# A change to a kernel

A Trainium2 kernel in raw Bass for eight cores. Each change is traced through the code before it is run; then its result is given, and at the end why.

## The inputs

From the reference program:

~~~python
D_MODEL = 1024
BATCH = 8
SEQ = 2048
DEPTH = 2
DEC_BATCH = 128
DEC_SEQ = 4
PAST_LEN = 16384
PAGE_SIZE = 128
EXPAND = 2
D_MIX = EXPAND * D_MODEL
D_A = D_MIX // 2
D_B = D_MIX - D_A
N_HEADS_A = 8
HEAD_DIM_A = D_A // N_HEADS_A
N_HEADS_B = 8
CONV_A_W = 31
CONV_B_W = 3
D_IN = 3 * D_A + 4 * D_B
RMS_EPS = 1e-6
LN_EPS = 1e-5
kernel_name = "hybrid_conformer_shortconv_decode_step"
def setup_inputs(seed: int = 0) -> dict:
    key = jax.random.key(seed)
    ks = jax.random.split(key, 14)
    f32 = jnp.float32
    x_prompt = jax.random.normal(ks[0], (BATCH, SEQ, D_MODEL), f32)
    x_sample = jax.random.normal(ks[1], (DEC_BATCH, DEC_SEQ, D_MODEL), f32)
    state_conv_a = 0.5 * jax.random.normal(ks[2], (DEPTH, DEC_BATCH, CONV_A_W - 1, D_A), f32)
    state_conv_b = 0.5 * jax.random.normal(ks[3], (DEPTH, DEC_BATCH, CONV_B_W - 1, D_B), f32)
    norm_g = 1.0 + 0.02 * jax.random.normal(ks[4], (DEPTH, D_MODEL), f32)
    w_in = jax.random.normal(ks[5], (DEPTH, D_MODEL, D_IN), f32) * D_MODEL ** -0.5
    conv_a_w = jax.random.normal(ks[6], (DEPTH, CONV_A_W, D_A), f32) * CONV_A_W ** -0.5
    conv_a_b = 0.01 * jax.random.normal(ks[7], (DEPTH, D_A), f32)
    ln_a_g = 1.0 + 0.02 * jax.random.normal(ks[8], (DEPTH, D_A), f32)
    ln_a_b = 0.01 * jax.random.normal(ks[9], (DEPTH, D_A), f32)
    conv_b_w = jax.random.normal(ks[10], (DEPTH, CONV_B_W, D_B), f32) * CONV_B_W ** -0.5
    w_out = jax.random.normal(ks[11], (DEPTH, D_MIX, D_MODEL), f32) * D_MIX ** -0.5
    final_g = 1.0 + 0.02 * jax.random.normal(ks[12], (D_MODEL,), f32)
    return {"x_prompt": x_prompt, "x_sample": x_sample,
            "state_conv_a": state_conv_a, "state_conv_b": state_conv_b,
            "norm_g": norm_g, "w_in": w_in, "conv_a_w": conv_a_w, "conv_a_b": conv_a_b,
            "ln_a_g": ln_a_g, "ln_a_b": ln_a_b, "conv_b_w": conv_b_w, "w_out": w_out,
            "final_g": final_g}
~~~

## The kernel

This version passes the check below. Parts that the changes do not touch are left out, as marked.

~~~python
from contextlib import ExitStack
import numpy as np
import concourse.bass as bass
import concourse.mybir as mybir
from concourse.bass_utils import run_bass_kernel_spmd
F32 = mybir.dt.float32
BF16 = mybir.dt.bfloat16
AF = mybir.ActivationFunctionType
ALU = mybir.AluOpType
N_CORES = 8
D = 1024
DEPTH = 2
SEQ = 2048
NS = 16
DS = 4
NSD = NS * DS
T = SEQ + NSD
KC = 8
WA = 31
WB = 3
RMS_EPS = 1e-6
LN_EPS = 1e-5
BLOCKS = [(0, 424), (424, 424), (848, 424), (1272, 424), (1696, 416)]
NB = len(BLOCKS)
BW = 424
NPL = SEQ - BLOCKS[-1][0]
NW = 10
HP = 16
HQ = NPL // 2
QN = SEQ // 2
UQ = HP + QN
UHN = (WA - 1) * NS
USW = NS * (WA - 1 + DS)
NM = 4
NT = 8
RW = BW + 4 * (NM - 1)
NR = 2
NSQ = 4
VHN = (WB - 1) * NS
VSW = NS * (WB - 1 + DS)
A, B = "A", "B"
class Rot:
    def __init__(self, ids):
        self.ids = list(ids)
        self.i = 0
    def next(self):
        v = self.ids[self.i % len(self.ids)]
        self.i += 1
        return v
def weight_order():
    order, at = [], {}
# ... lines 52 to 66 left out
W_ORDER, W_AT = weight_order()
# ... lines 68 to 80 left out
W_USER = weight_user()
def weight_slots():
    slot, before, n = [], [], 0
# ... lines 84 to 100 left out
W_SLOT, W_BEFORE = weight_slots()
W_COUNT = [W_SLOT[:i + 1].count(s) for i, s in enumerate(W_SLOT)]
def plan():
    out = []
    th, tt, d2, ac, rr, banks = Rot(range(2)), Rot(range(2)), Rot(range(2)), Rot(range(2)), Rot(range(3)), Rot(range(8))
    w = {"loaded": 0, "dead": 0}
    def add(what, *key, at=None):
        out.append((what, key, at))
    def wload(n, gate=None):
        for _ in range(n):
            i = w["loaded"]
            if i < len(W_ORDER) and (W_BEFORE[i] is None or W_BEFORE[i] < w["dead"]):
                add("wload", w["loaded"], at=gate)
                w["loaded"] += 1
    def wneed(i):
        wload(i - w["loaded"])
    def squares(n, b):
        for kp in range(4):
            add("sq", n, b, kp)
    def sums(n, b, bank):
        for kp in range(4):
            add("ss", n, b, kp, at=bank)
    def root(n, b):
        add("rr", n, b, at=rr.next())
    def stats(n, b, bank):
        squares(n, b)
        sums(n, b, bank)
        root(n, b)
    def apply(n, b, ks=range(KC)):
        for k in ks:
            add("ha", n, b, k)
    def final(b, ks, split=False):
        for k in ks:
            if split:
                add("fscale", b, k)
                add("fmul", b, k)
            else:
                add("fin", b, k)
            if k % 2:
                add("ystore", b, k // 2)
    def norm(n, b, ks):
        if n < DEPTH:
            apply(n, b, ks)
        else:
            final(b, ks)
    def conv(h, p, bk):
        for half in range(2):
            add("conv", h, p, half, at=bk[half])
        for half in range(2):
            add("cast", h, p, half, at=bk[half])
    bd = {}
    def mean(h, b, bank):
        add("mean", h, b, at=bank)
        add("d2", h, b, at=(bank, d2.next()))
        bd[h, b] = bank
    def var(h, b, bank):
        add("var", h, b, at=bank)
    def rstd(h, b, bank):
        add("rstd", h, b, at=(bank, 2 if b == NB - 1 else b % 2))
    tt_of = {}
    def norm_tt(h, b):
        tt_of[h, b] = tt.next()
        add("tt", h, b, at=(bd[h, b], tt_of[h, b]))
    def silu(h, b):
        add("silu", h, b, at=tt_of[h, b])
    def y(h, b):
        add("y", h, b, at=tt_of[h, b])
    th_of = {}
    def tanh(h, b, bank):
        th_of[h, b] = th.next()
        add("tanh", h, b, at=(bank, th_of[h, b]))
    def glu(h, b, bank):
        add("u", h, b, at=(bank, th_of[h, b]))
        add("copy", h, b)
# ... lines 175 to 239 left out
    def late_single(b, prev2):
        if b == 0 and prev2 is not None:
            norm_tt(prev2, 4)
            silu(prev2, 4)
    def out_block(o, b, next_bank, hook=None):
        for m in range(KC):
            bk = next_bank()
            add("out", o, b, m, at=bk)
            add("add", o, b, m, at=bk)
            if hook is not None:
                hook(m)
    def samples(h):
        j = h % 8
        w["dead"] += 3
        if j == 7:
            wload(1)
        add("samp", h, 0)
        wload(1 if j == 7 else 2)
        add("samp", h, 1)
        if j < 7:
            add("hista", h + 1)
    step_banks = ((2, 3, 1), (0, 2, 3), (1, 0, 2), (3, 1, 2), (0, 1, 0))
    def first_head():
        wneed(3)
        bk = [((0, 1, 2), (3, 4, 5))[b % 2] for b in range(NB - 1)]
        def gate(b):
            add("gate", 0, b, at=bk[b][0])
        def value_z(b):
            add("val", 0, b, at=bk[b][1])
            add("z", 0, b, at=bk[b][2])
        def evac(b):
            tanh(0, b, bk[b][0])
            glu(0, b, bk[b][1])
            add("sz", 0, b, at=bk[b][2])
        stats(0, 0, 6)
        add("cw_a", 0)
        add("cw_b")
        add("bias", at=7)
        add("cbias", at=7)
# ... lines 279 to 308 left out
        tanh(0, 4, sg)
        mean(0, 0, 6)
        add("val", 0, 4, at=sv)
        glu(0, 4, sv)
        mean(0, 1, 7)
        add("z", 0, 4, at=sz)
        add("sz", 0, 4, at=sz)
        var(0, 0, 4)
        var(0, 1, 5)
        rstd(0, 0, 4)
        rstd(0, 1, 5)
        add("prep", 1)
        samples(0)
    def a_step(h, b, cur, prev, prev2):
        l, j = divmod(h, 8)
        sg, sv, sz = step_banks[b]
        def extra(at):
# ... lines 326 to 335 left out
            if h == 8:
                if b == 0 and at == 2:
                    apply(1, 3, range(5))
                elif b == 0 and at == 3:
                    sums(1, 4, 6)
                    root(1, 4)
                elif b == 1 and at == 2:
                    apply(1, 3, range(5, KC))
# ... lines 344 to 357 left out
        pipe(2, b, cur, prev, prev2)
        extra(2)
        add("z", h, b, at=sz)
        add("sz", h, b, at=sz)
        pipe(3, b, cur, prev, prev2)
        extra(3)
        if b == NB - 1:
            samples(h)
        elif b == 2:
            wload((0, 2, 3, 3, 2, 3, 3, 3)[j], gate=("u", h, 2))
    pend = []
    def taps(h, b, acc):
        add("taps", h, b, at=acc)
    def flush():
        while pend:
            h, b = pend.pop(0)
            acc = ac.next()
            taps(h, b, acc)
            add("yb", h, b, at=acc)
    def b_step(h, b, first, mid=None, pre=None):
        l, j = divmod(h, 8)
        last = b == NB - 1
        prev = 8 * l + 7
        if first:
            bz, bg, bc, bh = ((2, 3, 0, 1), (0, 1, 2, 3), (0, 1, 2, 3), (2, 3, 0, 1), (0, 1, 2, 3))[b]
            pipe(0, b, None, prev, prev - 1)
        else:
            bz, bg = banks.next(), banks.next()
        add("bz", h, b, at=bz)
        if b == (2 if j < 4 else 4):
            add("bhist", h)
        if first:
            pipe(1, b, None, prev, prev - 1)
        add("szb", h, b, at=bz)
        if first:
            late_single(b, prev - 1)
        add("bg", h, b, at=bg)
        add("gbz", h, b, at=bg)
        if first:
            pipe(2, b, None, prev, prev - 1)
        if pend and pend[0][1] % 2:
            flush()
        if pre is not None:
            pre()
        if not first:
            bc = banks.next()
        slot = th.next()
        add("bc", h, b, at=bc)
        add("cg", h, b, at=(bc, slot))
        if mid is not None:
            mid()
        if not first:
            bh = banks.next()
        add("bh", h, b, at=bh)
        if first:
            pipe(3, b, None, prev, prev - 1)
        if j > 3 and b in (2, 4):
            add("carry", h, b)
        add("v", h, b, at=(bh, slot))
        if not first:
            flush()
        pend.append((h, b))
        if last and not first:
            flush()
    def last_heads(l):
        o, n = 4 * l + 3, l + 1
        end = n == DEPTH
        wneed(W_AT[B, l, 7] + 8)
        def out_squares(b):
            out_block(o, b, banks.next)
            squares(n, b)
        def sums_root(b):
            sums(n, b, banks.next())
            root(n, b)
        mids = {(4, 2): 0, (5, 2): 1, (4, 4): 2}
        pres = {(4, 3): 0, (5, 3): 1, (5, 4): 2}
        after = {(4, 3): [(0, range(3))], (5, 3): [(0, range(3, 6))], (6, 2): [(0, range(6, 8)), (1, range(1))],
                 (6, 3): [(1, range(1, 4))], (7, 2): [(1, range(4, 7))], (7, 3): [(1, range(7, 8))],
                 (5, 4): [(2, range(4))], (6, 4): [(2, range(4, 8))]}
        for blocks in ((0, 1), (2, 3), (4,)):
            for j in range(4, 8):
                for b in blocks:
                    mid = mids.get((j, b))
                    pre = pres.get((j, b))
                    b_step(8 * l + j, b, False, (lambda: out_squares(mid)) if mid is not None else None,
                           (lambda: sums_root(pre)) if pre is not None else None)
                    for rows in after.get((j, b), ()):
                        norm(n, *rows)
                    if b == NB - 1:
                        w["dead"] += 4
                        wload(4)
        add("bstore", l)
        out_squares(3)
        def hook(m):
            if m == 5:
                sums_root(3)
                if end:
                    final(3, range(6, KC), True)
            if m % 2:
                add("sq", n, 4, m // 2)
        out_block(o, 4, banks.next, hook)
        w["dead"] += 4
        if end:
            sums(n, 4, banks.next())
            final(3, range(6))
            root(n, 4)
            final(4, range(KC))
    add("consts")
# ... lines 466 to 471 left out
    for l in range(DEPTH):
        for j in range(8):
            h = 8 * l + j
            if h == 0:
                first_head()
                continue
            prev = h - 1 if j else None
            prev2 = h - 2 if j > 1 else None
            wneed(W_AT[A, l, j] + (7 if j == 4 else 3))
            for b in range(NB):
                a_step(h, b, h, prev, prev2)
                if j == 4 and b >= 1:
                    out_block(4 * l, b - 1, Rot(out_rot[b]).next)
                if j == 5 and b == 0:
                    out_block(4 * l, NB - 1, Rot(out_rot[b]).next)
                    w["dead"] += 4
                if b == 0 and j == 0:
# ... lines 489 to 496 left out
        for j in range(4):
# ... lines 498 to 504 left out
            for b in range(NB):
                if j == 0:
                    b_step(h, b, True)
                    if b == NB - 1:
                        w["dead"] += 4
                    wload(4)
                    out_block(4 * l + o, b, Rot(b0_rot[b]).next)
                    if b == 1:
                        add("astore", l)
                    if b % 2:
                        hp, bp = pend.pop(0)
                        acc = ac.next()
                        taps(hp, bp, acc)
                        add("yb", hp, bp, at=acc)
                    elif b == NB - 1:
                        flush()
                else:
                    b_step(h, b, False, (lambda: out_block(4 * l + o, b - 2, banks.next)) if o and b >= 2 else None)
                    if b == NB - 1:
                        w["dead"] += 4
                    wload(4)
            if o and j:
                out_block(4 * l + o, NB - 2, banks.next)
                out_block(4 * l + o, NB - 1, banks.next)
            if o:
                w["dead"] += 4
        last_heads(l)
    return out
PLAN = plan()
SIGNALS = {"taps": lambda h, b: 7 if b == NB - 1 else 3, "rr": lambda n, b: 2, "rstd": lambda h, b: 2,
           "samp": lambda h, half: 6,
           "u": lambda h, b: 5 if b == NB - 1 else 1, "v": lambda h, b: 5 if b == NB - 1 else 2 if h % 8 > 3 else 1}
def counts():
    table, total = {}, {}
    for what, key, _ in PLAN:
        total[what] = total.get(what, 0) + SIGNALS.get(what, lambda *k: 1)(*key)
        table[(what, *key)] = total[what]
    return table
COUNT = counts()
RR_SLOT = {key: at for what, key, at in PLAN if what == "rr"}
RR_BANK = {(key[0], key[1]): at for what, key, at in PLAN if what == "ss"}
D2_SLOT = {key: at[1] for what, key, at in PLAN if what == "d2"}
class Once:
    def __init__(self, engine):
        self.engine = engine
        self.seen = {}
    def wait_ge(self, sem, value):
        if self.seen.get(sem.num, 0) < value:
            self.engine.wait_ge(sem, value)
            self.seen[sem.num] = value
def build_nc():
    nc = bass.Bass("TRN2", target_bir_lowering=False)
    es = ExitStack()
    def din(name, shape, dt=F32):
        return nc.dram_tensor(name, list(shape), dt, kind="ExternalInput").ap()
    def dout(name, shape, dt=F32):
        return nc.dram_tensor(name, list(shape), dt, kind="ExternalOutput").ap()
# ... lines 562 to 564 left out
    cw_a_d = din("cw_a", [128, DEPTH, 8, 2 * NM * NT])
    cw_b_d = din("cw_b", [128, DEPTH, 8, WB])
    vecs_d = din("vecs", [128, 72])
    hist_a_d = din("hist_a", [128, DEPTH, 8, UHN + WA])
    hist_b_d = din("hist_b", [128, DEPTH, 8, (WB - 1) * NS])
    sa_orig = din("sa_orig", [DEPTH, NS, WA - 1, D])
    cmat_d = din("cmat", [128, 160])
    um_d = din("um", [128, 4, 128])
    y_fm = dout("y_fm", [128, KC * T])
    oa_p = dout("oa_p", [128, DEPTH, 8, WA - 1])
    ob_p = dout("ob_p", [128, DEPTH, 8, WB - 1])
    oa_copy = dout("oa_copy", [DEPTH, NS, WA - 1 - DS, D])
    oa_new = dout("oa_new", [128, DEPTH, 8, NSD])
    ob_new = dout("ob_new", [128, DEPTH, 8, NSD])
    def sb(name, shape, dt):
        return es.enter_context(nc.sbuf_tensor(name, list(shape), dt))
    x_sb = sb("x_sb", [128, KC * T], F32)
    h_sb = sb("h_sb", [128, KC, T], BF16)
    y_sb = sb("y_sb", [128, 4, T], BF16)
    ubuf = sb("ubuf", [128, 2, UQ], BF16)
    vsam = sb("vsam", [128, VSW], BF16)
    usam = sb("usam", [128, USW], BF16)
    rep = sb("rep", [128, NR, NT, RW], BF16)
    wsl = sb("wsl", [128, NW, 1024], BF16)
    wc = sb("wc", [128, 2, NM * NT, 32], BF16)
    um = sb("um_sb", [128, 4, 128], BF16)
    sq = sb("sq", [128, NSQ, 2, BW], BF16)
    d2 = sb("d2", [128, 2, BW], BF16)
    cb = sb("cb", [128, 2, BW], BF16)
    th_t = sb("th_t", [128, 2, BW], F32)
    sz_t = sb("sz_t", [128, 6, BW], F32)
    rstd_t = sb("rstd_t", [128, 3, BW], F32)
    tt_t = sb("tt_t", [128, 2, BW], F32)
    acc = sb("acc", [128, 2, BW], F32)
    prod = sq[:].rearrange("p a b n -> p (a b n)").bitcast(F32)[:, 0:32 * WA].rearrange("p (k n) -> p k n", k=WA)
    cbs = sb("cbs", [128, NSD], BF16)
    cmat16 = sb("cmat16", [128, 128], BF16)
    oa_t = sb("oa_t", [128, 8 * (WA - 1 + NSD)], F32)
    oa_last = oa_t[:, 0:8 * (WA - 1)].rearrange("r (j k) -> r j k", j=8)
    oa_tok = oa_t[:, 8 * (WA - 1):].rearrange("r (j k) -> r j k", j=8)
    ob_last = oa_t[:, 0:8 * (WB - 1)].rearrange("r (j k) -> r j k", j=8)
    hista = sb("hista", [128, 2, 512], F32)
    vc = sb("vc", [128, 4, 2, 2], BF16)
    histb = sb("histb", [128, DEPTH, 8, (WB - 1) * NS], F32)
    cmat = sb("cmat_sb", [128, 160], F32)
    ones_s = sb("ones_s", [128, 128], BF16)
    ones_v = sb("ones_v", [128, 128], BF16)
    vecs = sb("vecs_sb", [128, 72], F32)
    cbias = sb("cbias", [128, 16], F32)
    cw_a = sb("cw_a_sb", [128, 8, 2 * NM * NT], F32)
    cw_b = sb("cw_b_sb", [128, DEPTH, 8, WB], F32)
    psum = es.enter_context(nc.psum_tensor("ps", [128, 8, 512], F32))
    rep_flat, wc_flat = rep[:].rearrange("r a t w -> r (a t w)"), wc[:].rearrange("r a t w -> r (a t w)")
    spare = ([rep_flat[:, 1024 * i:1024 * i + 1024] for i in range(6)] + [wc_flat[:, 1024 * i:1024 * i + 1024] for i in range(2)]
             + [hista[:, i, :].bitcast(BF16) for i in range(2)])
    stage_sem = {what: es.enter_context(nc.semaphore("s_" + what)) for what in dict.fromkeys(s[0] for s in PLAN)}
    def dma_sem(name):
        return es.enter_context(nc.semaphore("d_" + name))
# ... lines 623 to 625 left out
    rep_in = [dma_sem(f"rep{i}") for i in range(NR)]
    vecs_in, cmat_in, cwa_in, cwb_in, histb_in, um_in = [dma_sem(n) for n in ("vecs", "cmat", "cwa", "cwb", "histb", "um")]
    y_out = [dma_sem(f"y{q}") for q in range(4)]
    a_out, b_out, copy_out = dma_sem("a_out"), dma_sem("b_out"), dma_sem("copy_out")
    def done(what, *key, less=0):
        return stage_sem[what], COUNT[(what, *key)] - less
    def weight(i):
        return w_in[W_SLOT[i]], 16 * W_COUNT[i]
    def tile_of(i):
        return wsl[:, W_SLOT[i], :] if W_SLOT[i] < NW else spare[W_SLOT[i] - NW]
    def copied(h, p):
        n = 3 * h + p
        return rep_in[n % NR], 128 * (n // NR + 1)
    def bank(i, n):
        return psum[:, i, 0:n]
    def sz_slot(h, b):
        return b if b < NB - 1 else NB - 1 + h % 2
    def szb_slot(h, b):
        return b % 2 + 2 * (h % 2) if h % 8 > 3 and b < NB - 1 else sz_slot(h, b)
    def cols(b):
        return BLOCKS[b]
    def row(b, k):
        c0, n = BLOCKS[b]
        return x_sb[:, KC * c0 + k * n:KC * c0 + (k + 1) * n]
    def two_rows(b, q):
        c0, n = BLOCKS[b]
        return slice(KC * c0 + 2 * q * n, KC * c0 + (2 * q + 2) * n)
    def bias_of(h):
        return cbias[:, h:h + 1]
    def finals(b):
        return [(f, b, k) for k in range(KC) for f in ("fin", "fmul") if (f, b, k) in COUNT]
    def tensor(e):
        pe = Once(e)
        emptied = {}
        def claim(bk):
            if bk in emptied:
                pe.wait_ge(*done(*emptied[bk]))
        def project(i, l, b, bk, what):
            c0, n = cols(b)
            wt = tile_of(i)
            pe.wait_ge(*weight(i))
            claim(bk)
            for k in range(KC):
                pe.wait_ge(*done("ha", l, b, k))
                mm = e.matmul(bank(bk, n), lhsT=wt[:, k * 128:(k + 1) * 128], rhs=h_sb[:, k, c0:c0 + n],
                              start=(k == 0), stop=(k == KC - 1))
            mm.then_inc(stage_sem[what], 1)
        for what, key, at in PLAN:
            if what == "ss":
                n, b, kp = key
                nb = cols(b)[1]
                pe.wait_ge(*done("consts"))
                if kp == 0:
# ... lines 679 to 683 left out
                mm.then_inc(stage_sem["ss"], 1)
                emptied[at] = ("rr", n, b)
            elif what == "bias":
                claim(at)
# ... lines 688 to 691 left out
            elif what in ("gate", "val", "z"):
                h, b = key
                l, j = divmod(h, 8)
                project(W_AT[A, l, j] + ("gate", "val", "z").index(what), l, b, at, what)
                emptied[at] = ({"gate": "tanh", "val": "u", "z": "sz"}[what], h, b)
            elif what in ("bz", "bg", "bc", "bh"):
                h, b = key
                l, j = divmod(h, 8)
                project(W_AT[B, l, j] + ("bz", "bg", "bc", "bh").index(what), l, b, at, what)
                emptied[at] = ({"bz": "szb", "bg": "gbz", "bc": "cg", "bh": "v"}[what], h, b)
# ... lines 702 to 715 left out
            elif what == "mean":
# ... lines 717 to 727 left out
                if single:
                    pe.wait_ge(*done("cmat16"))
                    pe.wait_ge(*done("samp", h, 1))
                    mm = e.matmul(psum[:, at, NPL:cols(b)[1]], lhsT=cmat16[:], rhs=cbs[:], start=False, stop=True, skip_group_check=True)
                mm.then_inc(stage_sem["mean"], 1)
                emptied[at] = ("tt", h, b)
            elif what == "var":
# ... lines 735 to 740 left out
            elif what == "out":
# ... lines 742 to 746 left out
                for kk in range(4):
                    pe.wait_ge(*weight(i0 + kk))
                    pe.wait_ge(*done("y" if part < 2 else "yb", 8 * l + 4 * (part % 2) + kk, b))
                for kk in range(4):
                    mm = e.matmul(bank(at, n), lhsT=tile_of(i0 + kk)[:, m * 128:(m + 1) * 128], rhs=y_sb[:, kk, c0:c0 + n],
# ... lines 752 to 754 left out
    def scalar(e):
        act = Once(e)
        root_free, th_free, sz_free, d2_free = {}, {}, {}, {}
        for what, key, at in PLAN:
# ... lines 759 to 766 left out
            elif what == "cw_b":
                e.dma_start(out=cw_b[:], in_=cw_b_d).then_inc(cwb_in, 16)
            elif what == "histb":
                e.dma_start(out=histb[:], in_=hist_b_d).then_inc(histb_in, 16)
# ... lines 771 to 789 left out
            elif what == "rr":
# ... lines 791 to 793 left out
                for reader in root_free.get(at, ()):
                    act.wait_ge(*done(*reader))
                e.activation(out=rstd_t[:, at, 0:nb], in_=bank(RR_BANK[n, b], nb), func=AF.Ln, bias=RMS_EPS).then_inc(stage_sem["rr"], 1)
                act.wait_ge(*done("rr", n, b, less=1))
                e.activation(out=rstd_t[:, at, 0:nb], in_=rstd_t[:, at, 0:nb], func=AF.Exp, scale=-0.5).then_inc(stage_sem["rr"], 1)
                root_free[at] = [("ha", n, b, KC - 1)] if n < DEPTH else finals(b)
            elif what == "tanh":
# ... lines 801 to 825 left out
            elif what == "d2":
                h, b = key
                bk, slot = at
                n = cols(b)[1]
                act.wait_ge(*done("mean", h, b))
                act.wait_ge(*done("cbias"))
                if slot in d2_free:
# ... lines 833 to 835 left out
            elif what == "rstd":
# ... lines 837 to 840 left out
                for reader in root_free.get(slot, ()):
                    act.wait_ge(*done(*reader))
                e.activation(out=rstd_t[:, slot, 0:n], in_=bank(bk, n), func=AF.Ln, bias=LN_EPS).then_inc(stage_sem["rstd"], 1)
                act.wait_ge(*done("rstd", h, b, less=1))
                e.activation(out=rstd_t[:, slot, 0:n], in_=rstd_t[:, slot, 0:n], func=AF.Exp, scale=-0.5).then_inc(stage_sem["rstd"], 1)
                root_free[slot] = [("tt", h, b)]
            elif what == "silu":
                h, b = key
                n = cols(b)[1]
                act.wait_ge(vecs_in, 16)
                act.wait_ge(*done("tt", h, b))
                e.activation(out=tt_t[:, at, 0:n], in_=tt_t[:, at, 0:n], func=AF.Silu,
                             scale=vecs[:, 32 + h:33 + h], bias=vecs[:, 48 + h:49 + h]).then_inc(stage_sem["silu"], 1)
            elif what == "fscale":
                b, k = key
                c0, n = cols(b)
                act.wait_ge(*done("sq", DEPTH, b, 3))
                e.activation(out=row(b, k), in_=row(b, k), func=AF.Copy,
                             scale=vecs[:, 64 + k:65 + k]).then_inc(stage_sem["fscale"], 1)
    def vector(e):
        dve = Once(e)
        tt_free, acc_free = {}, {}
        for what, key, at in PLAN:
# ... lines 864 to 870 left out
            elif what == "ha":
                n, b, k = key
                c0, nb = cols(b)
                dve.wait_ge(vecs_in, 16)
                dve.wait_ge(*done("rr", n, b))
                if n == 0:
                    dve.wait_ge(x_in[b][k // 2], 16)
# ... lines 878 to 880 left out
                e.scalar_tensor_tensor(out=h_sb[:, k, c0:c0 + nb], in0=row(b, k), scalar=vecs[:, 8 * n + k:8 * n + k + 1],
                                       in1=rstd_t[:, slot, 0:nb], op0=ALU.mult, op1=ALU.mult).then_inc(stage_sem["ha"], 1)
            elif what == "fin":
                b, k = key
                c0, n = cols(b)
                dve.wait_ge(*done("rr", DEPTH, b))
                dve.wait_ge(*done("add", 4 * DEPTH - 1, b, k))
                slot = RR_SLOT[DEPTH, b]
                e.scalar_tensor_tensor(out=row(b, k), in0=row(b, k), scalar=vecs[:, 64 + k:65 + k],
                                       in1=rstd_t[:, slot, 0:n], op0=ALU.mult, op1=ALU.mult).then_inc(stage_sem["fin"], 1)
            elif what == "prep":
                h, = key
                l, j = divmod(h, 8)
                dve.wait_ge(cmat_in, 16)
                dve.wait_ge(cwa_in, 16 * (l + 1))
# ... lines 896 to 900 left out
                e.tensor_tensor(
                    out=wc[:, h % 2, :, :].rearrange("r a (c p) -> r a c p", p=2),
                    in0=cmat[:, 128:160].rearrange("r (c p) -> r c p", p=2).unsqueeze(1).broadcast_to([128, NM * NT, 16, 2]),
                    in1=cw_a[:, j, :].rearrange("r (a p) -> r a p", p=2).unsqueeze(2).broadcast_to([128, NM * NT, 16, 2]),
                    op=ALU.mult).then_inc(stage_sem["prep"], 1)
            elif what == "hist":
                h, = key
# ... lines 908 to 911 left out
            elif what == "u":
                h, b = key
                bk, slot = at
                l, j = divmod(h, 8)
                n = cols(b)[1]
                q0 = HP + BW * (b // 2)
                dve.wait_ge(*done("tanh", h, b))
# ... lines 919 to 922 left out
                if b < NB - 1:
                    e.scalar_tensor_tensor(out=ubuf[:, b % 2, q0:q0 + n], in0=th_t[:, slot, 0:n], scalar=1.0, in1=bank(bk, n),
                                           op0=ALU.add, op1=ALU.mult).then_inc(stage_sem["u"], 1)
                    continue
                hw = (WA - 1) // 2
                e.scalar_tensor_tensor(out=ubuf[:, :, q0:q0 + HQ], in0=th_t[:, slot, 0:NPL].rearrange("r (p q) -> r p q", p=2), scalar=1.0,
                                       in1=bank(bk, NPL).rearrange("r (p q) -> r p q", p=2),
                                       op0=ALU.add, op1=ALU.mult).then_inc(stage_sem["u"], 1)
                if h:
                    dve.wait_ge(*done("samp", h - 1, 1))
                e.scalar_tensor_tensor(out=usam[:, UHN:USW], in0=th_t[:, slot, NPL:n], scalar=1.0, in1=psum[:, bk, NPL:n],
                                       op0=ALU.add, op1=ALU.mult).then_inc(stage_sem["u"], 1)
                if l:
                    dve.wait_ge(b_out, 32 * l)
                for q in range(2):
                    e.scalar_tensor_tensor(out=oa_last[:, j, hw * q:hw * q + hw], in0=th_t[:, slot, HQ * (q + 1) - hw:HQ * (q + 1)], scalar=1.0,
                                           in1=psum[:, bk, HQ * (q + 1) - hw:HQ * (q + 1)],
                                           op0=ALU.add, op1=ALU.mult).then_inc(stage_sem["u"], 1)
                e.scalar_tensor_tensor(out=oa_tok[:, j, :], in0=th_t[:, slot, NPL:n], scalar=1.0, in1=psum[:, bk, NPL:n],
                                       op0=ALU.add, op1=ALU.mult).then_inc(stage_sem["u"], 1)
            elif what == "cast":
                h, p, half = key
                n = HQ if p == 2 else BW
                dve.wait_ge(*done("conv", h, p, half))
                if p:
                    dve.wait_ge(*done("mean", h, 2 * p - 1))
                elif h:
                    dve.wait_ge(*done("mean", h - 1, NB - 1))
                e.tensor_copy(cb[:, half, 0:n], bank(at, n)).then_inc(stage_sem["cast"], 1)
            elif what == "tt":
                h, b = key
                bk, slot = at
                n = cols(b)[1]
                dve.wait_ge(*done("cbias"))
                dve.wait_ge(*done("rstd", h, b))
                if slot in tt_free:
                    dve.wait_ge(*done(*tt_free[slot]))
                rs = 2 if b == NB - 1 else b % 2
                e.scalar_tensor_tensor(out=tt_t[:, slot, 0:n], in0=bank(bk, n), scalar=bias_of(h), in1=rstd_t[:, rs, 0:n],
                                       op0=ALU.add, op1=ALU.mult).then_inc(stage_sem["tt"], 1)
                tt_free[slot] = ("y", h, b)
            elif what == "y":
                h, b = key
                l, j = divmod(h, 8)
                c0, n = cols(b)
                dve.wait_ge(*done("silu", h, b))
                dve.wait_ge(*done("sz", h, b))
                o = 4 * l + j // 4
                if o:
                    dve.wait_ge(*done("out", o - 1, b, KC - 1))
                e.tensor_tensor(out=y_sb[:, j % 4, c0:c0 + n], in0=tt_t[:, at, 0:n], in1=sz_t[:, sz_slot(h, b), 0:n],
                                op=ALU.mult).then_inc(stage_sem["y"], 1)
            elif what == "add":
                o, b, m = key
                c0, n = cols(b)
                dve.wait_ge(*done("out", o, b, m))
                e.tensor_tensor(out=row(b, m), in0=row(b, m), in1=bank(at, n), op=ALU.add).then_inc(stage_sem["add"], 1)
            elif what == "astore":
                l, = key
                dve.wait_ge(*done("u", 8 * l + 7, NB - 1))
                e.tensor_scalar_mul(out=oa_t[:], in0=oa_t[:], scalar1=0.5).then_inc(stage_sem["astore"], 1)
            elif what == "bhist":
                h, = key
                dve.wait_ge(histb_in, 16)
                if h:
                    dve.wait_ge(*done("taps", h - 1, NB - 1))
                e.tensor_copy(vsam[:, 0:VHN], histb[:, h // 8, h % 8, :]).then_inc(stage_sem["bhist"], 1)
            elif what == "gbz":
                h, b = key
                n = cols(b)[1]
                slot = szb_slot(h, b)
                dve.wait_ge(*done("bg", h, b))
                dve.wait_ge(*done("szb", h, b))
                e.tensor_tensor(out=sz_t[:, slot, 0:n], in0=bank(at, n), in1=sz_t[:, slot, 0:n], op=ALU.mult).then_inc(stage_sem["gbz"], 1)
            elif what == "v":
                h, b = key
                bk, slot = at
                l, j = divmod(h, 8)
                n = cols(b)[1]
                q0 = HP + BW * (b // 2)
                dve.wait_ge(*done("bh", h, b))
                dve.wait_ge(*done("cg", h, b))
                if j == 0:
                    for p in range(b // 2, min(b // 2 + 2, 3)):
                        dve.wait_ge(*copied(8 * l + 7, p))
                if b < NB - 1:
                    e.tensor_tensor(out=ubuf[:, b % 2, q0:q0 + n], in0=bank(bk, n), in1=th_t[:, slot, 0:n], op=ALU.mult).then_inc(stage_sem["v"], 1)
                    if j > 3:
                        e.tensor_tensor(out=vc[:, j - 4, b // 2, b % 2:b % 2 + 1], in0=psum[:, bk, n - 1:n], in1=th_t[:, slot, n - 1:n],
                                        op=ALU.mult).then_inc(stage_sem["v"], 1)
                    continue
                e.tensor_tensor(out=ubuf[:, :, q0:q0 + HQ], in0=bank(bk, NPL).rearrange("r (p q) -> r p q", p=2),
                                in1=th_t[:, slot, 0:NPL].rearrange("r (p q) -> r p q", p=2), op=ALU.mult).then_inc(stage_sem["v"], 1)
                e.tensor_tensor(out=vsam[:, VHN:], in0=psum[:, bk, NPL:n], in1=th_t[:, slot, NPL:n], op=ALU.mult).then_inc(stage_sem["v"], 1)
                dve.wait_ge(a_out, 32 * (l + 1))
                for q in range(2):
                    c = HQ * (q + 1) - 1
                    e.tensor_tensor(out=ob_last[:, j, q:q + 1], in0=psum[:, bk, c:c + 1], in1=th_t[:, slot, c:c + 1], op=ALU.mult).then_inc(stage_sem["v"], 1)
                e.tensor_tensor(out=oa_tok[:, j, :], in0=psum[:, bk, NPL:n], in1=th_t[:, slot, NPL:n], op=ALU.mult).then_inc(stage_sem["v"], 1)
            elif what == "carry":
                h, b = key
                c = HP + BW * (b // 2) - 1
                dve.wait_ge(*done("v", h, b - 1))
                e.tensor_copy(ubuf[:, :, c:c + 1], vc[:, h % 8 - 4, b // 2 - 1, :].unsqueeze(2)).then_inc(stage_sem["carry"], 1)
            elif what == "taps":
                h, b = key
                l, j = divmod(h, 8)
                n = cols(b)[1]
                if j > 3 and b > 1:
                    dve.wait_ge(*done("carry", h, b - b % 2))
                q0 = HP + BW * (b // 2)
                ac = acc[:, at, :]
                def tap(out, v, k, step):
                    wcol = cw_b[:, l, j, k:k + 1]
                    if k == 0:
                        ins = e.tensor_scalar_mul(out=out, in0=v, scalar1=wcol)
                    else:
                        dve.wait_ge(*done("taps", h, b, less=SIGNALS["taps"](h, b) - step))
                        ins = e.scalar_tensor_tensor(out=out, in0=v, scalar=wcol, in1=out, op0=ALU.mult, op1=ALU.add)
                    ins.then_inc(stage_sem["taps"], 1)
                dve.wait_ge(cwb_in, 16)
                if at in acc_free:
                    dve.wait_ge(*done(*acc_free[at]))
                acc_free[at] = ("yb", h, b)
                dve.wait_ge(*done("v", h, b, less=4 if b == NB - 1 else 0))
                if b == NB - 1:
                    a3 = ac[:, 0:NPL].rearrange("r (p q) -> r p q", p=2)
                    tap(a3, ubuf[:, :, q0 - 1:q0 - 1 + HQ], 0, 0)
                    tap(a3, ubuf[:, :, q0:q0 + HQ], 2, 1)
                    tap(ac[:, 0:HQ], ubuf[:, 1, q0 - 1:q0 - 1 + HQ], 1, 2)
                    tap(ac[:, HQ:NPL], ubuf[:, 0, q0:q0 + HQ], 1, 3)
                    dve.wait_ge(*done("v", h, b, less=3))
                    dve.wait_ge(*done("bhist", h))
                    for k in range(WB):
                        tap(ac[:, NPL:n], vsam[:, NS * k:NS * k + NSD], k, 4 + k)
                else:
                    p = b % 2
                    o1 = q0 if p else q0 - 1
                    if p == 0:
                        dve.wait_ge(*done("v", h, b + 1))
                    tap(ac[:, 0:n], ubuf[:, p, q0 - 1:q0 - 1 + n], 0, 0)
                    tap(ac[:, 0:n], ubuf[:, 1 - p, o1:o1 + n], 1, 1)
                    tap(ac[:, 0:n], ubuf[:, p, q0:q0 + n], 2, 2)
            elif what == "yb":
                h, b = key
                l, j = divmod(h, 8)
                c0, n = cols(b)
                dve.wait_ge(*done("taps", h, b))
                dve.wait_ge(*done("gbz", h, b))
                dve.wait_ge(*done("out", 4 * l + 1 + j // 4, b, KC - 1))
                e.tensor_tensor(out=y_sb[:, j % 4, c0:c0 + n], in0=acc[:, at, 0:n], in1=sz_t[:, szb_slot(h, b), 0:n],
                                op=ALU.mult).then_inc(stage_sem["yb"], 1)
    def gpsimd(e):
        pool = Once(e)
        for what, key, at in PLAN:
            if what == "wload":
                i, = key
                where, l, c = W_ORDER[i]
                if at is not None and at[0] == "x":
                    pool.wait_ge(x_in[at[1]][at[2]], 16)
                elif at is not None:
                    pool.wait_ge(*done(*at))
                if W_BEFORE[i] is not None:
                    pool.wait_ge(*done(*W_USER[W_BEFORE[i]]))
                if W_SLOT[i] >= NW + 8:
                    pool.wait_ge(*done("hist", 8 * l + 7))
                    pool.wait_ge(*done("samp", 8 * l + 7, 1))
                elif W_SLOT[i] >= NW:
                    pool.wait_ge(*done("conv", 8 * l + 7, 2, 1))
                e.dma_start(out=tile_of(i), in_=(w_in_r if where == "in" else w_out_r)[l, c]).then_inc(w_in[W_SLOT[i]], 16)
            elif what == "um":
                pool.wait_ge(x_in[NB - 1][3], 16)
                e.dma_start(out=um[:], in_=um_d).then_inc(um_in, 16)
            elif what == "samp":
                h, half = key
                t0 = 32 * half
                u = usam[:, t0:t0 + 32]
                if half == 0:
                    pool.wait_ge(hista_in[h % 2], 16 * (h // 2 + 1))
                    pool.wait_ge(*done("hist", h))
                    pool.wait_ge(*done("u", h, NB - 1, less=3))
                    if h % 8 == 0:
                        pool.wait_ge(*done("ss", h // 8, NB - 1, 3))
                if half or h:
                    pool.wait_ge(*done("samp", h - 1 + half, 1 - half))
                e.tensor_tensor(
                    out=prod[:, :, :], in0=bass.AP(u.tensor, u.offset, [list(u.ap[0]), [NS, WA], [1, 32]]),
                    in1=hista[:, h % 2, UHN:UHN + WA].unsqueeze(2).broadcast_to([128, WA, 32]), op=ALU.mult).then_inc(stage_sem["samp"], 1)
                n = WA
                step = 1
                while n > 2:
                    m = (n + 1) // 2
                    pool.wait_ge(*done("samp", h, half, less=6 - step))
                    e.tensor_tensor(out=prod[:, 0:n - m, :], in0=prod[:, 0:n - m, :], in1=prod[:, m:n, :], op=ALU.add).then_inc(stage_sem["samp"], 1)
                    n = m
                    step += 1
                pool.wait_ge(*done("samp", h, half, less=1))
                if h and half == 0:
                    pool.wait_ge(*done("mean", h - 1, NB - 1))
                e.tensor_tensor(out=cbs[:, t0:t0 + 32], in0=prod[:, 0, :], in1=prod[:, 1, :], op=ALU.add).then_inc(stage_sem["samp"], 1)
            elif what == "fmul":
                b, k = key
                c0, n = cols(b)
                pool.wait_ge(*done("fscale", b, k))
                pool.wait_ge(*done("rr", DEPTH, b))
                slot = RR_SLOT[DEPTH, b]
                e.tensor_tensor(out=row(b, k), in0=row(b, k), in1=rstd_t[:, slot, 0:n], op=ALU.mult).then_inc(stage_sem["fmul"], 1)
    def sync(e):
        sp = Once(e)
        for b, (c0, n) in enumerate(BLOCKS):
            for q in range(4):
                e.dma_start(out=x_sb[:, two_rows(b, q)], in_=xT[:, two_rows(b, q)]).then_inc(x_in[b][q], 16)
        for what, key, at in PLAN:
            if what == "copy":
                h, b = key
                p, last = b // 2, b == NB - 1
                rn = (HQ if last else BW) + 4 * (NM - 1)
                q0 = BW * p
                slot = (3 * h + p) % NR
                sp.wait_ge(*done("u", h, b, less=4 if last else 0))
                if b % 2 == 0 and 3 * h + p >= NR:
                    hp, pp = divmod(3 * h + p - NR, 3)
                    sp.wait_ge(*done("conv", hp, pp, 1))
                if h == 8 and b == 0:
# ... lines 1147 to 1170 left out
            elif what == "ystore":
                b, q = key
                c0, n = cols(b)
                for k in (2 * q, 2 * q + 1):
                    sp.wait_ge(*done("fmul" if ("fmul", b, k) in COUNT else "fin", b, k))
                e.dma_start(out=y_fm[:, two_rows(b, q)], in_=x_sb[:, two_rows(b, q)]).then_inc(y_out[q], 16)
        for q in range(4):
# ... lines 1178 to 1181 left out
    block = es.enter_context(nc.Block())
    block.tensor(tensor)
    block.scalar(scalar)
    block.vector(vector)
# ... lines 1186 to 1189 left out
_NC_CACHE = {}
def _get_nc():
    if "nc" not in _NC_CACHE:
        _NC_CACHE["nc"] = build_nc()
    return _NC_CACHE["nc"]
def _prep_shared(norm_g, w_in, conv_a_w, conv_a_b, ln_a_g, ln_a_b, conv_b_w, w_out, final_g):
# ... lines 1196 to 1214 left out
    um = um.reshape(128, 4, 128)
    cw_b = np.ascontiguousarray(np.asarray(conv_b_w, f).reshape(DEPTH, WB, 8, 128).transpose(3, 0, 2, 1))
    def pv(v):
        return np.asarray(v, f).reshape(-1, 8, 128).transpose(2, 0, 1).reshape(128, -1)
# ... lines 1219 to 1222 left out
    cmat[:, 128:160] = 0.5 * np.tile(np.repeat(np.eye(16, dtype=f), 2, axis=1), (8, 1))
    return dict(w_in_r=w_in_r, w_out_r=w_out_r, cw_a=cw_a, cw_b=cw_b, vecs=vecs, cmat=cmat, um=um)
def _token_order():
    order = []
    for b in range(0, NB, 2):
        c0 = BLOCKS[b][0]
        c1 = c0 + 2 * BW if b + 1 < NB else SEQ
        order += list(range(c0, c1, 2)) + list(range(c0 + 1, c1, 2))
    return np.asarray(order + list(range(SEQ, T)))
def kernel(x_prompt, x_sample, state_conv_a, state_conv_b, norm_g, w_in, conv_a_w, conv_a_b,
# ... lines 1233 to 1281 left out
~~~

## The check

Each version is built for the chip and then run in the instruction-level simulator with its race detector on. The run must end, and the outputs must be finite and agree with the reference within bounds. A version can fail by a data race, a semaphore race, a deadlock, NaN or inf, wrong values, a read of memory that it has not written, or a refusal by the build. The simulator fills memory that was never written with NaN and refuses most reads of bytes that still belong to an earlier tile.

## Change 1, to the kernel above

~~~diff
--- before.py
+++ after.py
@@ -373,8 +373,10 @@
             h, b = pend.pop(0)
             acc = ac.next()
             taps(h, b, acc)
+            if h % 8 > 3 and b == NB - 1:
+                add("staps", h, b, at=acc)
             add("yb", h, b, at=acc)
-    def b_step(h, b, first, mid=None, pre=None):
+    def b_step(h, b, first, mid=None, pre=None, post=None):
         l, j = divmod(h, 8)
         last = b == NB - 1
         prev = 8 * l + 7
@@ -404,6 +406,8 @@
         slot = th.next()
         add("bc", h, b, at=bc)
         add("cg", h, b, at=(bc, slot))
+        if post is not None:
+            post()
         if mid is not None:
             mid()
         if not first:
@@ -440,7 +444,8 @@
                     mid = mids.get((j, b))
                     pre = pres.get((j, b))
                     b_step(8 * l + j, b, False, (lambda: out_squares(mid)) if mid is not None else None,
-                           (lambda: sums_root(pre)) if pre is not None else None)
+                           (lambda: sums(n, pre, banks.next())) if pre is not None else None,
+                           (lambda: root(n, pre)) if pre is not None else None)
                     for rows in after.get((j, b), ()):
                         norm(n, *rows)
                     if b == NB - 1:
@@ -531,7 +536,7 @@
         last_heads(l)
     return out
 PLAN = plan()
-SIGNALS = {"taps": lambda h, b: 7 if b == NB - 1 else 3, "rr": lambda n, b: 2, "rstd": lambda h, b: 2,
+SIGNALS = {"taps": lambda h, b: 3 if b < NB - 1 else 4 if h % 8 > 3 else 7, "staps": lambda h, b: 3, "rr": lambda n, b: 2, "rstd": lambda h, b: 2,
            "samp": lambda h, half: 6,
            "u": lambda h, b: 5 if b == NB - 1 else 1, "v": lambda h, b: 5 if b == NB - 1 else 2 if h % 8 > 3 else 1}
 def counts():
@@ -985,7 +990,7 @@
                 h, = key
                 dve.wait_ge(histb_in, 16)
                 if h:
-                    dve.wait_ge(*done("taps", h - 1, NB - 1))
+                    dve.wait_ge(*done("staps" if ("staps", h - 1, NB - 1) in COUNT else "taps", h - 1, NB - 1))
                 e.tensor_copy(vsam[:, 0:VHN], histb[:, h // 8, h % 8, :]).then_inc(stage_sem["bhist"], 1)
             elif what == "gbz":
                 h, b = key
@@ -1051,6 +1056,8 @@
                     tap(a3, ubuf[:, :, q0:q0 + HQ], 2, 1)
                     tap(ac[:, 0:HQ], ubuf[:, 1, q0 - 1:q0 - 1 + HQ], 1, 2)
                     tap(ac[:, HQ:NPL], ubuf[:, 0, q0:q0 + HQ], 1, 3)
+                    if j > 3:
+                        continue
                     dve.wait_ge(*done("v", h, b, less=3))
                     dve.wait_ge(*done("bhist", h))
                     for k in range(WB):
@@ -1068,6 +1075,8 @@
                 l, j = divmod(h, 8)
                 c0, n = cols(b)
                 dve.wait_ge(*done("taps", h, b))
+                if j > 3 and b == NB - 1:
+                    dve.wait_ge(*done("staps", h, b))
                 dve.wait_ge(*done("gbz", h, b))
                 dve.wait_ge(*done("out", 4 * l + 1 + j // 4, b, KC - 1))
                 e.tensor_tensor(out=y_sb[:, j % 4, c0:c0 + n], in0=acc[:, at, 0:n], in1=sz_t[:, szb_slot(h, b), 0:n],
@@ -1120,6 +1129,24 @@
                 if h and half == 0:
                     pool.wait_ge(*done("mean", h - 1, NB - 1))
                 e.tensor_tensor(out=cbs[:, t0:t0 + 32], in0=prod[:, 0, :], in1=prod[:, 1, :], op=ALU.add).then_inc(stage_sem["samp"], 1)
+            elif what == "staps":
+                h, b = key
+                l, j = divmod(h, 8)
+                n = cols(b)[1]
+                out = acc[:, at, NPL:n]
+                pool.wait_ge(cwb_in, 16)
+                pool.wait_ge(*done("v", h, b, less=3))
+                pool.wait_ge(*done("bhist", h))
+                if j > 4:
+                    pool.wait_ge(*done("yb", h - 1, b))
+                for k in range(WB):
+                    v, wcol = vsam[:, NS * k:NS * k + NSD], cw_b[:, l, j, k:k + 1]
+                    if k == 0:
+                        ins = e.tensor_scalar_mul(out=out, in0=v, scalar1=wcol)
+                    else:
+                        pool.wait_ge(*done("staps", h, b, less=WB - k))
+                        ins = e.scalar_tensor_tensor(out=out, in0=v, scalar=wcol, in1=out, op0=ALU.mult, op1=ALU.add)
+                    ins.then_inc(stage_sem["staps"], 1)
             elif what == "fmul":
                 b, k = key
                 c0, n = cols(b)
~~~

### Trace

1. Hunks in order.
- `flush`: adds a plan entry `staps` between `taps` and `yb` for heads with h % 8 > 3 at b = 4.
- `b_step`: gains `post`, called after `cg` and before `mid`.
- `last_heads`: splits `sums_root(pre)` into sums at `pre` and root at `post`. This touches a PSUM bank, `rr` and `rstd_t`.
- `SIGNALS`: `taps` becomes 4 for those last blocks; `staps` is 3.
- `bhist`: its wait goes to `staps` where that exists.
- vector `taps`: leaves before the three sample taps; `yb` gains a `staps` wait.
- gpsimd: new `staps` code over `acc[:, at, NPL:n]`, `vsam` and `cw_b`.

2. Counts. NPL = 2048 - 1696 = 352 and n = 416, so the sample part is columns 352:416. At b = 4, j > 3, DVE issues four taps with steps 0 to 3. The wait `less=SIGNALS["taps"](h, b) - step` gives less = 3, 2, 1 for steps 1, 2, 3, meaning 1, 2 and 3 taps completed. For j < 4 the count stays 7. The Pool chain emits three increments, and `less=WB - k` gives 2 at k = 1 and 1 at k = 2, so each instruction waits for its predecessor. `stage_sem` is built from PLAN names, so `staps` receives its own semaphore, incremented by Pool alone.

3. Do plan entries and code agree on which blocks move? `staps` is added only in `flush`. The direct path in the j = 0 loop pops heads with h % 8 = 0 only. Heads 4 to 7 run in `last_heads` with `first` False. At b = 4, `if last and not first: flush()` emits `taps`, `staps`, `yb`. All eight (h, 4) pairs that leave DVE early therefore have a `staps`. `acc_free[at]` is set before the `continue`, so slot tracking survives.

4. Are the inputs of the Pool taps complete? They read `vsam[:, NS*k:NS*k+64]`: 0:64, 16:80, 32:96. `bhist` writes 0:32, and the second `v` instruction writes 32:96. With five `v` signals, `less=3` means two have completed, which is exactly past the `vsam` write. The `bhist` and `cwb_in` waits cover the rest.

5. May DVE overwrite `vsam` while Pool still reads it? Formerly one engine did both. For h = 5, `bhist` is planned at b = 4 ahead of `v`, and now waits for `staps(4, 4)`. Heads 6 and 7 are the same. For h = 8, `bhist` is at b = 2 and finds `("staps", 7, 4)`. The later `v(8, 4)` follows that wait on the DVE queue. For h = 4, head 3 has the old seven taps, with the old wait. The hazard closes at the changed `bhist` line.

6. Is the `acc` slot free when Pool writes it? There are two slots in rotation. Just before the (4,) group the order is taps(7,2), taps(7,3), then (4,4), (5,4), (6,4), (7,4), naming heads by j. So (4,4) reuses the slot of (7,2), whose `yb` reads columns 0:424 and thus overlaps 352:416. The Pool has no `yb` wait at j = 4, which looks suspicious.

Its `v(4,4)` wait supplies the order. `mids[(4,4)] = 2` puts the out block 2 before `bh(4,4)` on PE. The out code waits `yb` for `8 * l + 4 * (part % 2) + kk`, which for the last part is heads 4 to 7 at block 2. The line assigning `part` is left out, but the four-part form and o = 4l+3 fit. `v(4,4)` waits for that `bh`. Independently, `yb(7,2)` is earlier on the DVE queue, which the Trainium skill's PSUM page calls strict FIFO. Issue order alone is not completion, but Pool waits on the increment of `v(4,4)`, a later DVE instruction, so both arguments hold.

7. Other trips over the slots. At j = 5 the old holder is (7,3), and Pool waits `yb(4,4)`; the `yb` count for that includes `yb(7,3)`. At j = 6 the old holder is (4,4), and the wait is `yb(5,4)`, later again. At j = 7 it is (5,4), with the wait on `yb(6,4)`. In the other direction, `yb` waits for both `taps` and `staps` before reading 0:416, and the slot's next `taps` waits for that `yb`. Concurrent prompt taps write 0:352, disjoint bytes.

8. Can Pool now block something that `staps` needs? Pool runs in plan order. `staps(h,4)` waits for `v`, `bhist` and `yb(h-1,4)`, all earlier in the plan. The printed weight loads before it wait for users already planned, because `dead` rises after a step. The loads planned after (h,4) are only delayed. Later `fmul` entries are behind all `staps` and no `staps` needs them. No cycle follows.

9. Moved root. For (4,3): PE does sums of block 0 in one bank, then `bc` in the next; ACT does `cg`, then `rr`. `bc` never needs `rr`, as its bank differs in the eight-bank rotation. A later claim of the sums bank waits `emptied[at] = ("rr", n, b)`, and that entry is planned before any mid or `bh` takes another bank. The lambdas read `pre` inside the same iteration. Calls to `rr.next()` keep their order, and `after` rows begin once `b_step` has returned, so `ha` and `fin` follow their root.

10. Operands on Pool: `vsam` bf16, `cw_b` an fp32 [128, 1] scalar, `acc` fp32, all SBUF from partition 0; none is in PSUM. Each Q7 core handles its own partitions, and the waits between the chain's steps satisfy the completion warning. The unsettled point is whether the builder admits `tensor_scalar_mul` and `scalar_tensor_tensor` with a pointer scalar on GpSimd; the kernel's own Pool work is `tensor_tensor`. The Trainium skill does not say that this form is barred, and I take the engine to be described as general elementwise cores, though its page calls it the wrong choice for ordinary elementwise arithmetic.

11. Arithmetic is the same three taps in the same order with fp32 accumulation, and each column is written by k = 0 before it is read.

12. Weighing: the riskiest new access is Pool's write of `acc[:, at, 352:416]` at j = 4, closed by `yb(7,2)` through out block 2, `bh` and the `v` wait. The `vsam` reuse is closed by the new `bhist` wait. A build refusal of the Pool instruction form remains the main doubt; no printed fact shows it. The forecast is a pass.

Verdict before the run: it passes the check (chance of passing: 66 in 100).

### Result

The version was refused by the build.

~~~text
ValueError: I-15084: Engine Pool is invalid for TensorScalarPtr instruction. Must be DVE. A scalar_tensor_tensor runs only on the Vector engine (DVE), and the compiler refuses the program. Use nc.vector.scalar_tensor_tensor
  line 1262, in kernel: nc = _get_nc()
  line 1220, in _get_nc: _NC_CACHE["nc"] = build_nc()
  line 1213, in build_nc: block.gpsimd(gpsimd)
  line 1148, in gpsimd: ins = e.scalar_tensor_tensor(out=out, in0=v, scalar=wcol, in1=out, op0=ALU.mult, op1=ALU.add)
~~~

## Trying a fix

The message refuses scalar_tensor_tensor on Engine Pool: it runs only on DVE. Its last frame, line 1148 in gpsimd, is the change's `ins = e.scalar_tensor_tensor(...)`, reached at k = 1 of the new `staps` loop; step 10 left this form open. The call at k = 0, `tensor_scalar_mul`, had already returned. No other printed Pool code uses the refused call. A repair can form three products and their sum on Pool with `tensor_tensor`, the form `samp` uses, with fp32 scratch of 3 * 64 columns. The printed SBUF tensors add up to 212192 bytes of about 212992, so an idle buffer is preferable: `tt_t`, whose printed users are the A heads' `tt`, `silu` and `y`. A wait of Pool for `y(8l+7, 4)` puts its writes behind those users; `yb`, which waits for `staps`, precedes the next layer's `tt` on DVE.

~~~diff
--- before.py
+++ after.py
@@ -1140,12 +1140,14 @@
                 if j > 4:
                     pool.wait_ge(*done("yb", h - 1, b))
-                for k in range(WB):
-                    v, wcol = vsam[:, NS * k:NS * k + NSD], cw_b[:, l, j, k:k + 1]
-                    if k == 0:
-                        ins = e.tensor_scalar_mul(out=out, in0=v, scalar1=wcol)
-                    else:
-                        pool.wait_ge(*done("staps", h, b, less=WB - k))
-                        ins = e.scalar_tensor_tensor(out=out, in0=v, scalar=wcol, in1=out, op0=ALU.mult, op1=ALU.add)
-                    ins.then_inc(stage_sem["staps"], 1)
+                pool.wait_ge(*done("y", 8 * l + 7, NB - 1))
+                v = vsam[:, 0:VSW]
+                part = tt_t[:, 0, 0:WB * NSD].rearrange("r (k n) -> r k n", k=WB)
+                e.tensor_tensor(
+                    out=part, in0=bass.AP(v.tensor, v.offset, [list(v.ap[0]), [NS, WB], [1, NSD]]),
+                    in1=cw_b[:, l, j, :].unsqueeze(2).broadcast_to([128, WB, NSD]), op=ALU.mult).then_inc(stage_sem["staps"], 1)
+                pool.wait_ge(*done("staps", h, b, less=2))
+                e.tensor_tensor(out=part[:, 0, :], in0=part[:, 0, :], in1=part[:, 1, :], op=ALU.add).then_inc(stage_sem["staps"], 1)
+                pool.wait_ge(*done("staps", h, b, less=1))
+                e.tensor_tensor(out=out, in0=part[:, 0, :], in1=part[:, 2, :], op=ALU.add).then_inc(stage_sem["staps"], 1)
             elif what == "fmul":
                 b, k = key
~~~

Pool now issues one product over 3 x 64 columns and two adds, so `staps` keeps three signals and the sum its order. The windows 0:64, 16:80 and 32:96 lie inside `vsam`. Between heads, the wait for `yb(h-1, 4)` also protects the scratch. The new risk is a left-out user of `tt_t` during heads 4 to 7; the moved `root` and the `acc` reuse at j = 4 have also never run. The printed waits cover both, so a pass is likely. Chance of passing: 82 in 100.

The patched version passed the check.

The pass confirms that `staps` stays on Pool with three `tensor_tensor` instructions, and that the moved `root` and the `acc` reuse hold in this check; nothing was run on a chip. The patch cures the fault and gives up no part of the change. It adds a wait for `y(8l+7, 4)`, which was not tested alone. That `tt_t` is idle in heads 4 to 7 rests partly on left-out lines.

## Why change 1 failed

The deciding rule comes from the build's message: `scalar_tensor_tensor` is an instruction of the Vector engine alone, whatever its operands. Before the change the three sample taps were issued in `vector(e)`, the one engine allowed for the two of them that are `scalar_tensor_tensor`, so the rule was met without any wait or count. The order that the change added around `vsam` and `acc` has no bearing on this refusal.

On a chip. The build refuses this version, so no program exists and nothing reaches a chip.

The trace in hindsight. Step 10 went wrong. It named the exact doubt, "whether the builder admits `tensor_scalar_mul` and `scalar_tensor_tensor` with a pointer scalar on GpSimd", then leaned towards legal because it found no bar on the form and the engine was "described as general elementwise cores". Absence of a ban is not a permission.

The printed code gave a warning: every printed `scalar_tensor_tensor` before the change stands in `vector(e)`, while the printed Pool compute in `samp` and `fmul` is all `tensor_tensor`. That `fmul` form sits beside a split in which ACT applies the scale vector and Pool only multiplies two tensors. This was a hint, not proof; the rule itself is in the message. Step 12 carried the same leaning into its forecast of a pass, which was wrong.

Step 6 took a PE chain through left-out lines for the slot of `acc`, conceding that `part` is not printed. The patched version keeps those waits and passed with the race detector on, which agrees with the step's conclusion, though the run does not show which wait supplies the order. Step 2's counts recount correctly, as do step 4's `vsam` ranges.

To carry over. When a change moves work from the Vector engine to Pool, check each instruction form separately against what Pool already runs in the kernel; a `scalar_tensor_tensor` cannot move there and must be rewritten, for example as `tensor_tensor` steps.
